# A change to a kernel

A Trainium2 kernel in Tile. Each change is traced through the code before it is run; then its result is given, and at the end why.

## The inputs

From the reference program:

~~~python
D_MODEL = 1024
BATCH = 1
SEQ = 1024
DEPTH = 1
D_MIX = D_MODEL
N_MIXERS = 4
GROUP_W = D_MIX // N_MIXERS
HEAD_DIM = 64
N_HEADS_GROUP = GROUP_W // HEAD_DIM
QK_SCALE = HEAD_DIM ** -0.5
POOL_WINDOWS = (2, 4, 8, 16)
POOL_CH = GROUP_W // len(POOL_WINDOWS)
MAX_WINDOW = 16
RWKV_DECAY_LORA = 64
RWKV_A_LORA = 64
RWKV_GATE_LORA = 128
RWKV_COLS = 3 * GROUP_W + RWKV_DECAY_LORA + RWKV_A_LORA + RWKV_GATE_LORA
RWKV_GN_EPS = 64e-5
GLA_GATE_LORA = 16
GLA_GATE_TAU = 16.0
GLA_COLS = 4 * GROUP_W + GLA_GATE_LORA
CHUNK = 64
D_IN = GROUP_W + 4 * GROUP_W + RWKV_COLS + GLA_COLS
D_FF = 2816
NORM_EPS = 1e-6
GATE_FLOOR = 1e-30
kernel_name = 'hymba_style_pool_hgrn2_rwkv7_gla_macaron'
_drawn_inputs = setup_inputs
def setup_inputs(seed: int = 0) -> dict:
    key = jax.random.key(seed)
    ks = jax.random.split(key, 32)
    f32 = jnp.float32
    L, D, G = DEPTH, D_MODEL, GROUP_W
    def dense(k, shape, fan_in):
        return jax.random.normal(k, shape, f32) * fan_in ** -0.5
    def gain(k, shape):
        return 1.0 + 0.1 * jax.random.normal(k, shape, f32)
    def small(k, shape, s):
        return s * jax.random.normal(k, shape, f32)
    return {
        'x': jax.random.normal(ks[0], (BATCH, SEQ, D), f32),
        'norm_ffn1': gain(ks[1], (L, D)),
        'ffn1_w_in': dense(ks[2], (L, D, 2 * D_FF), D),
        'ffn1_w_out': dense(ks[3], (L, D_FF, D), D_FF),
        'norm_mix': gain(ks[4], (L, D)),
        'w_in': dense(ks[5], (L, D, D_IN), D),
        'w_out': dense(ks[6], (L, D_MIX, D), D_MIX),
        'pool_w': dense(ks[7], (L, len(POOL_WINDOWS), POOL_CH, POOL_CH), POOL_CH),
        'pool_b': small(ks[8], (L, G), 0.01),
        'pool_scale': gain(ks[9], (L, G)),
        'hgrn_lb_logits': small(ks[10], (L, G), 0.5),
        'hgrn_norm': gain(ks[11], (L, G)),
        'rwkv_mu': jax.random.uniform(ks[12], (L, RWKV_COLS), f32),
        'rwkv_w0': jax.random.uniform(ks[13], (L, G), f32, -4.0, 0.0),
        'rwkv_w2': dense(ks[14], (L, RWKV_DECAY_LORA, G), RWKV_DECAY_LORA),
        'rwkv_a0': small(ks[15], (L, G), 0.5),
        'rwkv_a2': dense(ks[16], (L, RWKV_A_LORA, G), RWKV_A_LORA),
        'rwkv_g2': dense(ks[17], (L, RWKV_GATE_LORA, G), RWKV_GATE_LORA),
        'rwkv_k_k': 0.85 + small(ks[18], (L, G), 0.1),
        'rwkv_k_a': gain(ks[19], (L, G)),
        'rwkv_r_k': small(ks[20], (L, G), 0.1),
        'rwkv_ln_w': gain(ks[21], (L, G)),
        'rwkv_ln_b': small(ks[22], (L, G), 0.01),
        'gla_w2': dense(ks[23], (L, GLA_GATE_LORA, G), GLA_GATE_LORA),
        'gla_b': small(ks[24], (L, G), 0.5),
        'gla_norm': gain(ks[25], (L, G)),
        'norm_ffn2': gain(ks[26], (L, D)),
        'ffn2_w_in': dense(ks[27], (L, D, 2 * D_FF), D),
        'ffn2_w_out': dense(ks[28], (L, D_FF, D), D_FF),
        'norm_final': gain(ks[29], (D,)),
    }
def setup_inputs(seed=0):
    import zlib
    import numpy as np
    out = dict(_drawn_inputs(seed))
    spreads = {}
    factors = {'pool_b': 8.0, 'rwkv_w2': 2.848, 'rwkv_k_k': 29.744, 'rwkv_ln_b': 26.139}
    for name, (base, spread) in spreads.items():
        noise = np.random.default_rng([zlib.crc32(name.encode()), seed]).standard_normal(out[name].shape)
        drawn = base * np.exp(spread * noise) if base else spread * noise
        out[name] = __import__('jax').numpy.asarray(drawn.astype(out[name].dtype))
    for name, factor in factors.items():
        out[name] = (out[name] * factor).astype(out[name].dtype)
    return out
~~~

## The kernel

This version passes the check below. Parts that the changes do not touch are left out, as marked.

~~~python
import numpy as np
import concourse.bass as bass
import concourse.tile as tile
from concourse import mybir
from concourse.masks import make_identity
F32 = mybir.dt.float32
F32R = mybir.dt.float32r
U32 = mybir.dt.uint32
AF = mybir.ActivationFunctionType
ALU = mybir.AluOpType
AX = mybir.AxisListType
PSUM = bass.MemoryType.PSUM
DRAM = bass.MemoryType.DRAM
P = 128
D = 1024
T = 1024
H = 512
KT = D // P
DFF = 2816
FT = DFF // P
# ... lines 21 to 27 stand in the diff
LAT = dict(vt=1.0, prep=12.0, score=1.7, inv=24.0, m0=0.7, m1=0.8, m2=1.0, m3=1.0, m4=1.0, m5=1.0, ch1=0.8,
           ch2=0.9, ch3=1.1, gn=9.0, gn2=0.8, ga=3.0, fetch=4.0, hg=4.0, z=1.3, lv=1.0, kt=1.0, gs=2.8, go=6.0,
           pool=10.0, decay=2.9, rstd=1.5, consts=14.4, rs0=2.8, rs1=4.2)
C_HQ, C_HF, C_HI, C_HG = 256, 512, 768, 1024
# ... lines 32 to 36 left out
NV = sum(n for _, n in VEC)
GLA_LEVELS = (1, 2, 4, 8, 16, 32)
NCST = P + 64 * len(GLA_LEVELS) + 33
def const_table():
# ... lines 41 to 46 left out
    for i, m in enumerate(GLA_LEVELS):
# ... lines 48 to 56 left out
class PE:
    def __init__(self, tc):
        self.tc, self.nc, self.on, self.last, self.clk = tc, tc.nc, False, None, 0.0
    def _add(self, ins, us):
        if self.on:
            if self.last is not None:
                self.tc.add_manual_dep(ins.ins, self.last.ins.name,
# ... lines 64 to 74 left out
    def transpose(self, out, src, ident):
        n = 1
        for d in out.shape[1:]:
            n *= d
        return self._add(self.nc.tensor.transpose(out, src, ident), max(n * 0.85e-3, 0.03))
# ... lines 80 to 82 left out
class Trunk:
    def __init__(self, tc, ctx, A, out):
# ... lines 85 to 88 left out
        self.cp = ctx.enter_context(tc.tile_pool(name="const", bufs=1))
        self.wp = ctx.enter_context(tc.tile_pool(name="weights", bufs=2))
        self.xp = ctx.enter_context(tc.tile_pool(name="acts", bufs=16))
        self.mm = self.pg = self.px = ctx.enter_context(tc.tile_pool(name="ps", bufs=2, space=PSUM))
        self.flip = 0
        self.dp = ctx.enter_context(tc.tile_pool(name="dram", bufs=1, space=DRAM))
        cp = self.cp
        self.ident = cp.tile([P, P], F32, name="ident")
        make_identity(nc, self.ident)
# ... lines 98 to 107 left out
        nc.vector.memset(self.mhalf, -0.5)
    def wload(self, src, nk, c, splits=2):
        nc = self.nc
        raw = self.wp.tile([P, 1088], F32, name="wraw")
# ... lines 112 to 129 stand in the diff
    def acc3(self, out, pairs, more=False):
        for _ in self.steps3(out, pairs, more):
            pass
    def steps3(self, out, pairs, more=False):
        te = self.te
        n = len(pairs)
        kw = dict(skip_group_check=True) if more else {}
        for i, ((ah, al), (bh, bl)) in enumerate(pairs):
            te.matmul(out, lhsT=ah, rhs=bh, start=i == 0 and not more, stop=False, **kw)
# ... lines 139 to 141 left out
    def split(self, src, scale=None, t=None):
        nc = self.nc
        if t is None:
            t = self.xp.tile([P, 2 * H], F32R, name="xs", bufs=16)
        hi, lo = t[:, 0:H], t[:, H:2 * H]
        if scale is None:
            nc.scalar.copy(hi, src)
            nc.vector.tensor_tensor(lo, src, hi.bitcast(F32), op=ALU.subtract)
        else:
            nc.scalar.activation(hi, src, AF.Identity, scale=scale)
            nc.vector.scalar_tensor_tensor(lo, src, scale, hi.bitcast(F32), op0=ALU.mult, op1=ALU.subtract)
        return hi, lo
    def rtile(self, dt=F32):
        return self.xp.tile([P, 1024], dt, name="gr", bufs=7)
    def gtile(self, dt=F32):
        return self.xp.tile([P, 1024], dt, name="gg", bufs=1)
    def pairs(self):
# ... lines 159 to 174 left out
            t = wk.tile([P, H], F32, name="tmp")
# ... lines 176 to 178 left out
        for _ in self.rstd_steps(h):
            pass
    def rstd_steps(self, h):
        nc, te = self.nc, self.te
        ps = self.px.tile([P, H], F32, name="px")
# ... lines 184 to 190 left out
        pb = self.px.tile([P, H], F32, name="px")
# ... lines 192 to 194 left out
        rb = self.cp.tile([P, H], F32, name="rsb", bufs=2)
# ... lines 196 to 203 left out
    def load_x(self, wk, h, xin):
# ... lines 205 to 209 left out
        nc.vector.tensor_scalar(tok, ss, 1.0 / D, NORM_EPS, op0=ALU.mult, op1=ALU.add)
        nc.gpsimd.tensor_tensor(tok, tok, self.mhalf[:, 0:4], op=ALU.pow)
        pb = self.px.tile([P, H], F32, name="px")
        for j in range(4):
            te.matmul(pb[:, j * P:(j + 1) * P], lhsT=tok[:, j:j + 1].broadcast_to([P, P]), rhs=self.ident,
                      start=True, stop=True)
        rb = self.cp.tile([P, H], F32, name="rsb", bufs=2)
        nc.scalar.copy(rb, pb)
        xg = []
        for k in range(KT):
            ps = self.bank()
            for j in range(4):
                te.transpose(ps[:, j * P:(j + 1) * P], xin[j][:, k * P:(k + 1) * P], self.ident)
            t = wk.tile([P, H], F32, name="tmp")
            nc.vector.scalar_tensor_tensor(t, ps, self.v["g1"][:, k:k + 1], rb, op0=ALU.mult, op1=ALU.mult)
            if k % 2 == 0:
                r = wk.tile([P, 2 * H], F32, name="hx", bufs=3)
                self.xd[k // 2, h] = self.dp.tile([P, 2 * H], F32, name=f"xa{k // 2}_{h}")
            nc.scalar.copy(r[:, k % 2 * H:(k % 2 + 1) * H], ps)
            if k % 2:
                nc.sync.dma_start(self.xd[k // 2, h], r)
            xg.append(t)
        return xg
    def pair_weights(self, wk, w_in, p, off):
        wv = w_in.rearrange("(k p) f -> p k f", p=P)
        ra = self.wp.tile([P, 1088], F32, name="wraw")[:, :KT * P]
        rb = wk.tile([P, KT * P], F32, name="wrawb", bufs=2)
        for i, r in enumerate((ra, rb)):
            o = off + (2 * p + i) * P
            self.nc.sync.dma_start(r.rearrange("p (k c) -> p k c", c=P), wv[:, :, o:o + P])
        return ra, rb
    ORDER7 = (1, 2, 5, 7, 6, 3, 4)
    def left(self, wk, raw, corner=False):
# ... lines 243 to 268 stand in the diff
        b = {n: pool.tile([P, H], F32, name=n) for n, pool in
             (("mm", self.mm), ("pg", self.pg), ("px", self.px), ("pq", self.pq)) if n != "pg" or not corner}
        where = {1: "mm", 6: "mm", 2: "pg", 5: "px", 3: "px", 7: "pq", 4: "pq"}
        kept = {}
        if corner:
            kept[1] = self.tmp(wk)
            nc.sync.dma_start(kept[1], p1)
        def keep(n):
            kept[n] = self.tmp(wk)
            nc.scalar.copy(kept[n], b[where[n]])
        for n, w in zip(self.ORDER7[2 * corner:], self.left(wk, raw, corner)):
            ps = b[where[n]]
            self.acc3(ps, [(w[q], right[n][q]) for q in range(4)], more=n in (3, 4) or n == 6 and not corner)
            if n in (1, 5, 7) or n == 6 and not corner:
                keep(n)
            if n == 2:
                done(0, 0, ps, kept[1])
            elif n == 7:
                nc.gpsimd.tensor_tensor(kept[5], kept[5], kept[7], op=ALU.add)
                if corner:
                    nc.gpsimd.tensor_tensor(kept[5], kept[5], kept[1], op=ALU.add)
            elif n == 6:
                done(1, 1, ps, kept[5])
                if corner:
                    nc.vector.tensor_tensor(kept[1], ps, kept[1], op=ALU.add)
                    kept[6] = kept[1]
            elif n == 3:
                done(0, 1, ps, kept[6])
# ... lines 297 to 303 stand in the diff
            g = self.tmp(wk)
# ... lines 305 to 327 stand in the diff
            self.nc.sync.dma_start(d, x.bitcast(F32))
        put(1, b11)
        put(2, b21)
        t1 = self.sub(b12, b11, b11)
        put(5, t1)
        put(7, self.sub(b22, b12, b12))
        t2 = self.sub(b22, t1, t1)
        put(6, t2)
        put(3, b22)
        put(4, self.sub(b21, t2, t2))
    def put_h(self, u, f, h):
        self.hd[f, h] = self.dp.tile([P, H], F32, name=f"h{self.which}d{f}_{h}")
        self.nc.sync.dma_start(self.hd[f, h], u)
    def tmp(self, wk):
        if self.which == 1:
            return wk.tile([P, H], F32, name="tmp")
        if self.spare is None:
            self.turn = (self.turn + 1) % 8
            t = self.rtile() if self.turn else self.gtile()
            self.spare = t[:, H:2 * H]
            return t[:, 0:H]
        t, self.spare = self.spare, None
        return t
    def sub(self, x, y, out):
        self.nc.vector.tensor_tensor(out, x, y, op=ALU.subtract)
# ... lines 353 to 359 stand in the diff
        first.append(self.pair_weights(wk, w_in, 0, DFF))
        right = {n: [] for n in self.ORDER7}
        x0 = self.load_x(wk, 0, xin0)
        for k in range(KT):
            right[1 if k < 4 else 2].append(self.split(x0[k]))
        g, u = self.pair(wk, first, right, 0)
        for t in (g, g):
            next(t)
        x1 = self.load_x(wk, 1, xin1)
        for t in (u, u):
            next(t)
        T1 = [self.sub(x1[q], x0[q], x0[q]) for q in range(4)]
        right[5] = [self.split(t) for t in T1]
        next(g)
        next(u)
        T3 = [self.sub(x1[4 + q], x1[q], x1[q]) for q in range(4)]
        right[7] = [self.split(t) for t in T3]
        next(g)
        next(u)
        T2 = [self.sub(x1[4 + q], T1[q], T1[q]) for q in range(4)]
        right[6] = [self.split(t, t=self.rtile(F32R) if q < 3 else self.gtile(F32R)) for q, t in enumerate(T2)]
        next(g)
        next(u)
        right[3] = [self.split(x1[4 + q], t=self.rtile(F32R)) for q in range(4)]
        next(g)
        next(u)
        T4 = [self.sub(x0[4 + q], T2[q], T2[q]) for q in range(4)]
        right[4] = [self.split(t, t=wk.tile([P, 2 * H], F32R, name="xe", bufs=4)) for t in T4]
        for t in (g, u):
            for _ in t:
# ... lines 390 to 396 stand in the diff
        self.norm_new()
        for k in range(KT):
            for h in range(2):
                self.norm_tile(wk, gname, k, h)
    def norm_new(self):
        self.xs = [[None, None] for _ in range(KT)]
        self.rs, self.rt, self.sq = [None, None], [None, None], [None, None]
    def norm_tile(self, wk, gname, k, h):
        self.xs[k][h] = self.split(self.x[k, h], self.v[gname][:, k:k + 1])
# ... lines 406 to 412 stand in the diff
        raws = [self.pair_weights(wk, w_in, 0, o) for o in (0, DFF)]
        x0 = [self.x[k, 0] for k in range(KT)]
        x1 = [self.x[k, 1] for k in range(KT)]
        g, u = self.pair(wk, raws, right, 0, self.p1[0])
        def both():
            next(g)
            next(u)
# ... lines 420 to 424 left out
        right[5] = [self.split(t) for t in T1]
        both()
        for k in range(4, KT):
            norm(k)
        T3 = [self.sub(x1[4 + q], x1[q], x1[q]) for q in range(4)]
        right[7] = [self.split(t) for t in T3]
        both()
        T2 = [self.sub(x1[4 + q], T1[q], T1[q]) for q in range(4)]
        more = lambda: wk.tile([P, 2 * H], F32R, name="xe", bufs=12)
        right[6] = [self.split(t, t=more()) for t in T2]
        both()
        right[3] = [self.split(x1[4 + q], t=more()) for q in range(4)]
        both()
        T4 = [self.sub(x0[4 + q], T2[q], T2[q]) for q in range(4)]
        right[4] = [self.split(t, t=more()) for t in T4]
# ... lines 440 to 450 stand in the diff
        self.p1[p] = []
        got = []
        for o in (0, DFF):
            w = self.wload([(wv[:, :, o + 2 * p * P:o + (2 * p + 1) * P], 0, None)], KT, P)
            a, c = self.bank(), self.bank()
            self.acc3(a, [(w[q], self.right[1][q]) for q in range(4)])
            both = wk.tile([P, 2 * H], F32, name="hx", bufs=3)
            k1, t = both[:, 0:H], both[:, H:2 * H]
            nc.scalar.copy(k1, a)
            self.keep_p1(k1, p)
            self.acc3(c, [(w[4 + q], self.right[2][q]) for q in range(4)])
            nc.vector.tensor_tensor(t, c, k1, op=ALU.add)
            got.append(t)
        nc.scalar.activation(got[0], got[0], AF.Silu)
        nc.vector.tensor_tensor(got[1], got[1], got[0], op=ALU.mult)
        self.put_h(got[1], 2 * p, 0)
    def keep_p1(self, t, p):
# ... lines 468 to 521 stand in the diff
                    t = tmp()
                    nc.scalar.activation(t, ps, AF.Identity, scale=0.5)
                    return t
                def onto(t, ps):
# ... lines 526 to 546 stand in the diff
                        else:
# ... lines 548 to 554 stand in the diff
                    else:
# ... lines 556 to 602 stand in the diff
                es.append(wk.tile([P, 2 * H], F32, name="xe", bufs=12))
            return es[-1][:, q % 2 * H:(q % 2 + 1) * H]
        self.etile = etile
        spare = []
        def tmp():
            if not spare:
# ... lines 609 to 654 stand in the diff
        self.final_norm(wk, 7, acc[7])
    def final_sum(self, wk, tt, c, a):
        if c == 0:
            self.ss[tt] = wk.tile([P, 2], F32, name="fss", bufs=8)
        t = wk.tile([P, 2 * H], F32, name="hx", bufs=3)[:, 0:H]
        self.nc.scalar.activation(t, a, AF.Square, accum_out=self.ss[tt][:, c:c + 1])
    def final_norm(self, wk, tt, a):
        nc = self.nc
        ss = self.ss[tt]
        r = wk.tile([P, 1], F32, name="frs", bufs=2)
        nc.gpsimd.tensor_tensor(r, ss[:, 0:1], ss[:, 1:2], op=ALU.add)
# ... lines 666 to 673 stand in the diff
        A, tc, nc = self.A, self.tc, self.nc
        with tc.tile_pool(name="f1", bufs=16) as wk:
            with tc.tile_pool(name="pq", bufs=2, space=PSUM) as self.pq:
                self.ffn1_in(wk, A["ffn1_w_in"][0])
# ... lines 678 to 682 left out
        with tc.tile_pool(name="f2", bufs=2) as wk:
            with tc.tile_pool(name="pq", bufs=2, space=PSUM) as self.pq:
                self.ffn2_in(wk, A["ffn2_w_in"][0])
                self.ffn2_out(wk, A["ffn2_w_out"][0])
    def mixers(self):
        tc = self.tc
        with tc.tile_pool(name="mc", bufs=1) as mc, tc.tile_pool(name="mx", bufs=2) as mx, \
                tc.tile_pool(name="po", bufs=1, space=PSUM) as po, \
                tc.tile_pool(name="py", bufs=1, space=PSUM) as py:
            self.mc, self.mx, self.po, self.py = mc, mx, po, py
            self.spill()
            self.pd, self.stored, self.xe, self.xl, self.hd, self.p1, self.which = {}, {}, {}, {}, {}, {}, 2
            self.plan()
            self.weave()
            self.w_out()
    def weave(self):
        te = self.te
        te.on, te.last, te.clk = True, None, 0.0
        consts = self.mix_consts()
        next(consts)
        self.threads = [Thread(self.rstd_steps(0), LAT["rs0"]), Thread(self.rstd_steps(1), LAT["rs1"]), Thread(self.ysplit()), Thread(consts, LAT["consts"]), Thread(self.rwkv()), Thread(self.gates())]
        dense = self.dense_stream()
        while True:
# ... lines 706 to 714 left out
        te.on = False
    def step(self, t):
# ... lines 717 to 732 left out
        for i, (_, body) in enumerate(jobs):
# ... lines 734 to 736 left out
    def plan(self):
        nc, v, mx = self.nc, self.v, self.mx
        on = {}
# ... lines 740 to 743 left out
                s = mx.tile([P, 528], F32, name="raw", bufs=2)[:, :H]
# ... lines 745 to 748 left out
            s = mx.tile([P, 528], F32, name="raw", bufs=2)[:, :H]
# ... lines 750 to 758 left out
        def plain(key, c0, post=None, hs=(0, 1)):
# ... lines 760 to 866 left out
        self.xd = {}
# ... lines 868 to 881 left out
    def fetch(self, tag, *key, bufs=4):
        t = self.mx.tile([P, H], F32, name=tag, bufs=bufs)
        self.nc.sync.dma_start(t, self.pd[key])
        return t
# ... lines 886 to 890 left out
    def wtok(self, c0, ga):
# ... lines 892 to 894 left out
        for kh in range(2):
            ks = slice(kh * 4, kh * 4 + 4)
            src = [(wv[:, ks, c0:c0 + 256], 0, 256)]
# ... lines 898 to 902 left out
        ps = self.mm.tile([P, H], F32, name="mm")
        yield from self.steps3(ps, [(w[k], self.xs[k][h]) for k in range(KT)])
        return ps
    def dense_p(self, w, key, hs, post=None):
# ... lines 907 to 913 left out
    def dense_mixed(self, w, j, key, hs, post=None):
        nc = self.nc
        for h in hs:
            ps = yield from self.dense(w, h)
            raw = self.mx.tile([P, 528], F32, name="raw", bufs=2)
# ... lines 919 to 930 left out
    def dense_tok(self, w, key, ga, hs):
        nc, te = self.nc, self.te
        n = 256 + (16 if ga is not None else 0)
        for h in hs:
            v = [self.stile().rearrange("p (j c) -> p j c", j=4) for _ in range(2)]
            gt = self.mx.tile([P, 4, 16], F32, name="gat", bufs=2) if ga is not None else None
            for j in range(4):
# ... lines 938 to 940 left out
                for pr in range(2):
                    nc.scalar.activation(v[pr][:, j], ps[:, pr * P:(pr + 1) * P], AF.Identity,
                                         scale=self.rt[h][:, j:j + 1])
# ... lines 944 to 951 left out
        ps = self.px.tile([P, H], F32, name="px")
        for j in range(4):
            te.transpose(ps[0:16, j * P:(j + 1) * P], gt[:, j], self.ident)
        g = self.mx.tile([P, 528], F32, name="raw", bufs=2)
# ... lines 956 to 959 left out
            ps = self.px.tile([P, H], F32, name="px")
            te.matmul(ps, lhsT=self.glaw[0:16, pr * P:(pr + 1) * P], rhs=g[0:16, :H], start=True, stop=True)
            l = self.mx.tile([P, 528], F32, name="raw", bufs=2)[:, :H]
# ... lines 963 to 975 left out
    def rwkv_unit(self, pr, h):
# ... lines 977 to 985 left out
        ps = self.px.tile([P, H], F32, name="px")
        te.matmul(ps, lhsT=self.w2a2[0:64, cs], rhs=wa[0:64], start=True, stop=True)
        sg = self.ttile()
        nc.scalar.activation(sg[:, :H], ps, AF.Sigmoid, bias=col("w0"))
        ps = self.px.tile([P, H], F32, name="px")
        te.matmul(ps, lhsT=self.w2a2[64:128, cs], rhs=wa[64:128], start=True, stop=True)
# ... lines 992 to 1005 left out
        ps = self.px.tile([P, H], F32, name="px")
# ... lines 1007 to 1030 left out
        ps = self.px.tile([P, H], F32, name="px")
# ... lines 1032 to 1042 left out
        for c2 in range(4):
            ps = self.px.tile([P, 4, P], F32, name="px")
            hd = c2 // 2
# ... lines 1046 to 1062 left out
            ps = self.px.tile([P, 4, P], F32, name="px")
# ... lines 1064 to 1067 left out
        ps = self.px.tile([P, H], F32, name="px")
# ... lines 1069 to 1075 left out
        ps = self.py.tile([P, H], F32, name="py")
# ... lines 1077 to 1155 left out
        ps = self.px.tile([P, H], F32, name="px")
        te.matmul(ps, lhsT=self.g2[:, cs], rhs=xg, start=True, stop=True)
        nc.scalar.copy(t[:, :H], ps)
        yield LAT["gn2"]
        ps = self.px.tile([P, H], F32, name="px")
# ... lines 1161 to 1164 left out
    def inverse(self, Ak):
# ... lines 1166 to 1182 left out
        xd = self.dp.tile([64, 16, 16], F32, name="xd", bufs=2)
# ... lines 1184 to 1194 left out
            ps = self.px.tile([P, H], F32, name="px")
# ... lines 1196 to 1200 left out
        ps = self.px.tile([P, H], F32, name="px")
# ... lines 1202 to 1208 left out
        ps = self.px.tile([P, H], F32, name="px")
# ... lines 1210 to 1221 left out
        ps = self.px.tile([P, 16, 32], F32, name="px")
# ... lines 1223 to 1226 left out
        ps = self.px.tile([P, 16, 32], F32, name="px")
# ... lines 1228 to 1231 left out
        ps = self.px.tile([P, 16, 32], F32, name="px")
# ... lines 1233 to 1242 left out
    def attend(self, pr, h, q, k, la, V, S):
# ... lines 1244 to 1254 left out
        def queries(i):
            m, nb, qv, kv, cv = views(i)
# ... lines 1257 to 1267 left out
        ps = self.px.tile([P, H], F32, name="px")
# ... lines 1269 to 1274 left out
        for i, m in enumerate(levels):
            m, nb, qv, kv, cv = views(i)
# ... lines 1277 to 1291 left out
        ps = self.pg.tile([P, 4, P], F32, name="pg")
# ... lines 1293 to 1297 left out
        ps = self.pg.tile([P, H], F32, name="pg")
# ... lines 1299 to 1310 left out
        for hd in range(2):
# ... lines 1312 to 1337 left out
        ps = self.pg.tile([P, H], F32, name="pg")
        for j in range(4):
            te.transpose(ps[:, j * P:(j + 1) * P], o[:, j * P:(j + 1) * P], self.ident)
        nc.vector.tensor_tensor(gate, ps, gate, op=ALU.mult)
# ... lines 1342 to 1395 left out
    def dense_pool(self, wt, tl, hs):
        nc, mx = self.nc, self.mx
        for h in hs:
            ps = yield from self.dense(wt, h)
            raw = mx.tile([P, 528], F32, name="raw", bufs=2)
# ... lines 1401 to 1409 left out
            src, lo = raw, 0
            done = {}
            for ps_, sh in seq:
# ... lines 1413 to 1418 left out
                src = dst
# ... lines 1420 to 1432 left out
        ps = self.px.tile([P, H], F32, name="px")
        te.matmul(ps, lhsT=self.pw[:, tl], rhs=w, start=True, stop=True)
# ... lines 1435 to 1451 left out
    def wout_early(self, w, n):
# ... lines 1453 to 1457 left out
        x = self.mx.tile([P, 528], F32, name="raw", bufs=2)[:, :H]
        nc.sync.dma_start(x, self.xd[n // 2, 0][:, n % 2 * H:(n % 2 + 1) * H])
        ps = self.mm.tile([P, H], F32, name="mm")
        yield from self.steps3(ps, [(w[k], self.ys[k]) for k in self.ORDER])
        nc.vector.tensor_tensor(x, ps, x, op=ALU.add)
        self.xe[n] = self.dp.tile([P, H], F32, name=f"xe{n}")
# ... lines 1464 to 1474 left out
    def corner_sum(self, w, p):
        nc = self.nc
        t, b = [], []
        for o in (0, 4):
            b.append(self.mm.tile([P, H], F32, name="mm"))
# ... lines 1480 to 1482 left out
        for ps in b:
# ... lines 1484 to 1489 left out
        self.p1[p] = []
        t = yield from self.corner_sum(w, p)
        self.eg = self.mx.tile([P, 528], F32, name="raw", bufs=2)[:, :H]
# ... lines 1493 to 1497 left out
    def w_out(self):
# ... lines 1499 to 1505 left out
        self.right = {1: [], 2: []}
        self.sq[1] = None
        for n in range(KT):
# ... lines 1509 to 1513 left out
            self.acc3(ps, [(w[k], ys[k]) for k in self.ORDER])
            nc.vector.tensor_tensor(x, ps, x, op=ALU.add)
            self.xl[n] = self.dp.tile([P, H], F32, name=f"xl{n}")
            nc.sync.dma_start(self.xl[n], x)
# ... lines 1518 to 1526 left out
            self.right[1 + n // 4].append(self.split(x0))
        self.rstd(1)
def host_layout(inp):
    f = lambda n: np.ascontiguousarray(inp[n])
    col = lambda a: np.ascontiguousarray(np.asarray(a).reshape(-1, P).T)
    src = {"g1": "norm_ffn1", "gm": "norm_mix", "g2": "norm_ffn2", "mu": "rwkv_mu", "pool_b": "pool_b",
# ... lines 1533 to 1535 left out
    arr = {"vec": np.concatenate([col(inp[src[n]]) for n, _ in VEC], axis=1)}
    arr["cst"] = const_table()
    arr["msk"] = arr["cst"][:, P:P + 64 * len(GLA_LEVELS)].astype(np.int32).view(np.uint32)
    arr["norm_final"] = np.asarray(inp["norm_final"]).reshape(1, D)
    for n in ("x", "ffn1_w_in", "ffn1_w_out", "w_in", "w_out", "pool_w", "rwkv_w2", "rwkv_a2", "rwkv_g2",
              "rwkv_ln_w", "gla_w2", "ffn2_w_in", "ffn2_w_out"):
        arr[n] = f(n)
    return {k: np.ascontiguousarray(v) for k, v in arr.items()}
def kernel(**inputs):
    from contextlib import ExitStack
# ... lines 1546 to 1552 stand in the diff
        arrays[f"in_{n}"] = a
    out = nc.dram_tensor("out", (1, T, D), F32, kind="ExternalOutput").ap()
    with tile.TileContext(nc) as tc, ExitStack() as ctx:
        Trunk(tc, ctx, A, out).run()
    r = _run(nc, [arrays], core_ids=[0])
    return r.results[0]["out"]
~~~

## The check

Each version is built for the chip and then run in the instruction-level simulator with its race detector on. The run must end, and the outputs must be finite and agree with the reference within bounds. A version can fail by a data race, a semaphore race, a deadlock, NaN or inf, wrong values, a read of memory that it has not written, or a refusal by the build. The simulator fills memory that was never written with NaN and refuses most reads of bytes that still belong to an earlier tile. Tile gives a tile its slot at its first write; tiles of one tag take their slots in the order in which the code first writes them, while other ready work may be reordered; a deadlock over slots is found when the kernel is built.

## Change 1, to the kernel above

~~~diff
--- before.py
+++ after.py
@@ -21,7 +21,9 @@
 NORM_EPS = 1e-6
 GN_EPS = 64e-5
 GATE_FLOOR = 1e-30
-CORNERS, MORE, STRASSEN, URGENT = 4, 2, 9, 80
+CORNERS, MORE, URGENT = 4, 4, 80
+PLAIN = {1: FT // 2 - 1, 2: 0}
+ORDER2 = (0, 1, 8, 2, 3, 9, 4, 5, 6, 7, 10)
 RC = float(np.exp(-0.5))
 JOBS = ("wa rkv0 gv gqk0 gqk1 hi rkv1 hfq0 gg0 hfq1 gg1 xg hg0 hg1 pool0 pool1",
         "wa rkv0 gv gg0 gqk0 gqk1 rkv1 hfq0 hfq1 hi gg1 xg hg0 hg1 pool0 pool1")
@@ -112,18 +114,15 @@
         rv = raw[:, :nk * c].rearrange("p (k c) -> p k c", c=c)
         for ap, off, n in src:
             nc.sync.dma_start(rv[:, :, off:off + (n or c)], ap)
-        step = nk // splits
-        res = []
+        hi, lo = self.wtiles()
+        n = nk * c // splits
         for s in range(splits):
-            hi = self.wp.tile([P, 544], F32R, name="whi", bufs=4)
-            lo = self.wp.tile([P, 544], F32R, name="wlo", bufs=4)
-            sl = slice(s * step * c, (s + 1) * step * c)
-            n = step * c
-            nc.scalar.copy(hi[:, :n], raw[:, sl])
-            nc.vector.tensor_tensor(lo[:, :n], raw[:, sl], hi[:, :n].bitcast(F32), op=ALU.subtract)
-            for j in range(step):
-                res.append((hi[:, j * c:(j + 1) * c], lo[:, j * c:(j + 1) * c]))
-        return res
+            sl = slice(s * n, (s + 1) * n)
+            nc.scalar.copy(hi[:, sl], raw[:, sl])
+            nc.vector.tensor_tensor(lo[:, sl], raw[:, sl], hi[:, sl].bitcast(F32), op=ALU.subtract)
+        return [(hi[:, j * c:(j + 1) * c], lo[:, j * c:(j + 1) * c]) for j in range(nk)]
+    def wtiles(self):
+        return self.wp.tile([P, 1088], F32R, name="whi", bufs=2), self.wp.tile([P, 1088], F32R, name="wlo", bufs=2)
     def bank(self):
         self.flip ^= 1
         return self.mm.tile([P, H], F32, name="mm" if self.flip else "pg")
@@ -243,26 +242,24 @@
         nc = self.nc
         ra, rb = raw
         a11, a12, a21, a22 = ra[:, 0:H], ra[:, H:2 * H], rb[:, 0:H], rb[:, H:2 * H]
-        def add(x, y, op):
-            t = wk.tile([P, H], F32, name="wsum", bufs=3)
-            nc.vector.tensor_tensor(t, x, y, op=op)
-            return t
-        def halves(a):
-            hi = self.wp.tile([P, 544], F32R, name="whi", bufs=4)
-            lo = self.wp.tile([P, 544], F32R, name="wlo", bufs=4)
-            nc.scalar.copy(hi[:, :H], a)
-            nc.vector.tensor_tensor(lo[:, :H], a, hi[:, :H].bitcast(F32), op=ALU.subtract)
-            return [(hi[:, j * P:(j + 1) * P], lo[:, j * P:(j + 1) * P]) for j in range(4)]
+        def operands(a, n):
+            hi, lo = self.wtiles()
+            nc.scalar.copy(hi[:, :n * H], a)
+            nc.vector.tensor_tensor(lo[:, :n * H], a, hi[:, :n * H].bitcast(F32), op=ALU.subtract)
+            for o in range(0, n * H, H):
+                yield [(hi[:, o + j * P:o + (j + 1) * P], lo[:, o + j * P:o + (j + 1) * P]) for j in range(4)]
         if not corner:
-            yield halves(a11)
-            yield halves(a12)
-        s1 = add(a21, a22, ALU.add)
-        yield halves(s1)
-        s2 = add(s1, a11, ALU.subtract)
-        yield halves(add(a11, a21, ALU.subtract))
-        yield halves(s2)
-        yield halves(add(a12, s2, ALU.subtract))
-        yield halves(a22)
+            yield from operands(ra[:, 0:2 * H], 2)
+        s13 = wk.tile([P, 2 * H], F32, name="wsum", bufs=2)
+        s24 = wk.tile([P, 2 * H], F32, name="wsum", bufs=2)
+        s1, s3, s2, s4 = s13[:, 0:H], s13[:, H:2 * H], s24[:, 0:H], s24[:, H:2 * H]
+        nc.vector.tensor_tensor(s1, a21, a22, op=ALU.add)
+        nc.vector.tensor_tensor(s3, a11, a21, op=ALU.subtract)
+        yield from operands(s13, 2)
+        nc.vector.tensor_tensor(s2, s1, a11, op=ALU.subtract)
+        nc.vector.tensor_tensor(s4, a12, s2, op=ALU.subtract)
+        yield from operands(s24, 2)
+        yield from operands(rb[:, H:2 * H], 1)
     def seven(self, wk, raw, right, done, p1=None):
         nc = self.nc
         corner = p1 is not None
@@ -297,7 +294,7 @@
             elif n == 4:
                 done(1, 0, ps, kept[6])
             yield
-    def pair(self, wk, raws, right, p, p1=(None, None)):
+    def pair(self, wk, raws, right, p, p1=(None, None), keep=None):
         nc = self.nc
         gate, us = {}, {}
         def gated(i, h, ps, other):
@@ -305,23 +302,29 @@
             nc.vector.tensor_tensor(g, ps, other, op=ALU.add)
             nc.scalar.activation(g, g, AF.Silu)
             gate[i, h] = g
+        plain = p == PLAIN[self.which]
         def up(i, h, ps, other):
             u = us[i, h] = self.tmp(wk)
             nc.vector.tensor_tensor(u, ps, other, op=ALU.add)
             nc.vector.tensor_tensor(u, u, gate[i, h], op=ALU.mult)
-            if p >= STRASSEN:
+            if plain and keep is None:
                 self.put_h(u, 2 * p + i, h)
+            elif plain:
+                keep[i, h] = self.split(u)
         def ups():
-            if p1[0] is not None and p < STRASSEN:
+            if p1[0] is not None and not plain:
                 us[0, 0] = self.tmp(wk)
                 nc.sync.dma_start(us[0, 0], self.hd[2 * p, 0])
             yield from self.seven(wk, raws[1], right, up, p1[1])
-            if p < STRASSEN:
-                self.put_seven(wk, us, p)
+            if not plain:
+                self.put_seven(wk, us, p, keep)
         return self.seven(wk, raws[0], right, gated, p1[0]), ups()
-    def put_seven(self, wk, us, p):
+    def put_seven(self, wk, us, p, keep):
         b11, b12, b21, b22 = us[0, 0], us[0, 1], us[1, 0], us[1, 1]
         def put(n, t):
+            if keep is not None:
+                keep[p, n] = self.split(t)
+                return
             x = wk.tile([P, 2 * H], F32R, name="hx", bufs=3)
             self.split(t, t=x)
             d = self.hs[p, n] = self.dp.tile([P, 2 * H], F32, name=f"hs{self.which}_{p}_{n}")
@@ -353,7 +356,7 @@
         return out
     def ffn1_in(self, wk, w_in):
         nc = self.nc
-        self.xd, self.hd, self.hs, self.which = {}, {}, {}, 1
+        self.xd, self.hd, self.hs, self.kept, self.which = {}, {}, {}, {}, 1
         xin0 = self.fetch_x([wk.tile([P, D], F32, name="xe", bufs=4) for _ in range(4)], 0)
         first = [self.pair_weights(wk, w_in, 0, 0)]
         xin1 = self.fetch_x([self.rtile() for _ in range(4)], 1)
@@ -390,7 +393,7 @@
                 pass
         for p in range(1, FT // 2):
             raws = [self.pair_weights(wk, w_in, p, o) for o in (0, DFF)]
-            for t in self.pair(wk, raws, right, p):
+            for t in self.pair(wk, raws, right, p, keep=self.kept if p == PLAIN[1] else None):
                 for _ in t:
                     pass
     def norm_operands(self, wk, gname):
@@ -406,7 +409,7 @@
         self.sumsq_add(wk, h, self.x[k, h])
     def ffn2_in(self, wk, w_in):
         nc = self.nc
-        self.which, self.spare, self.turn, self.hs = 2, None, 0, {}
+        self.which, self.spare, self.turn, self.hs, self.kept = 2, None, 0, {}, {}
         right = self.right
         for p in range(CORNERS, CORNERS + MORE):
             self.corner(wk, w_in, p)
@@ -440,11 +443,19 @@
         for t in (g, u):
             for _ in t:
                 pass
-        for p in range(1, FT // 2):
+        for p in ORDER2[1:]:
             raws = [self.pair_weights(wk, w_in, p, o) for o in (0, DFF)]
-            for t in self.pair(wk, raws, right, p, self.p1.get(p, (None, None))):
-                for _ in t:
-                    pass
+            last = p == FT // 2 - 1
+            g, u = self.pair(wk, raws, right, p, self.p1.get(p, (None, None)), self.kept if last else None)
+            for _ in g:
+                pass
+            if last:
+                for n in self.ORDER7:
+                    t = self.xp.tile([P, 2 * H], F32R, name="xs", bufs=16)
+                    self.fetch_hs(t, p - 1, n)
+                    self.kept[p - 1, n] = (t[:, 0:H], t[:, H:2 * H])
+            for _ in u:
+                pass
     def corner(self, wk, w_in, p):
         nc = self.nc
         wv = w_in.rearrange("(k p) f -> p k f", p=P)
@@ -468,54 +479,66 @@
         d = self.dp.tile([P, H], F32, name=f"p1_{p}_{len(self.p1[p])}")
         self.nc.sync.dma_start(d, t)
         self.p1[p].append(d)
-    def out_seven(self, wk, w_out, slot, tmp):
+    def fetch_hs(self, t, p, n):
+        self.tc.keep_in_program_order(self.nc.sync.dma_start(t.bitcast(F32), self.hs[p, n]))
+    def ahead(self, slot, pairs):
+        hs = {}
+        def steps():
+            for n in self.ORDER7:
+                for r, p in enumerate(pairs):
+                    t = slot()
+                    self.fetch_hs(t, p, n)
+                    hs[n, r] = (t[:, 0:H], t[:, H:2 * H])
+                    yield
+        return hs, steps()
+    def out_seven(self, wk, w_out, slot, tmp, blocks, hs, early, before=None, after=None):
         nc = self.nc
         wo = w_out.rearrange("(f p) d -> p f d", p=P)
         E = [None] * 4
-        blocks = [(0, STRASSEN % 2)] if STRASSEN % 2 else []
-        blocks += [(b, 2) for b in range(STRASSEN % 2, STRASSEN, 2)]
-        def weights(b0, nb, q):
+        nb, n = 2, 2 * P
+        two = lambda t: t[:, :2 * n].rearrange("p (j r c) -> p j r c", j=2, c=P)
+        def fetch(b0, q):
             raw = self.wp.tile([P, 1088], F32, name="wraw")[:, :nb * 512]
-            nc.sync.dma_start(raw.rearrange("p (f c) -> p f c", c=256),
-                              wo[:, 2 * b0:2 * b0 + 2 * nb, q * 256:(q + 1) * 256])
+            self.tc.keep_in_program_order(nc.sync.dma_start(
+                raw.rearrange("p (f c) -> p f c", c=256), wo[:, 2 * b0:2 * b0 + 2 * nb, q * 256:(q + 1) * 256]))
+            return raw
+        def weights(raw):
             a = raw.rearrange("p (r j i c) -> p i j r c", j=2, i=2, c=P)
-            n = nb * P
-            two = lambda t: t[:, :2 * n].rearrange("p (j r c) -> p j r c", j=2, c=P)
-            def halves(src, m):
-                hi = self.wp.tile([P, 544], F32R, name="whi", bufs=4)
-                lo = self.wp.tile([P, 544], F32R, name="wlo", bufs=4)
-                v = lambda t: two(t) if m == 2 else two(t)[:, 0]
+            def halves(src, m, at, tiles):
+                hi, lo = [t[:, at:at + m * n] for t in tiles]
+                v = lambda t: t.rearrange("p (j r c) -> p j r c", j=m, c=P)
                 nc.scalar.copy(v(hi), src)
                 nc.vector.tensor_tensor(v(lo), src, v(hi).bitcast(F32), op=ALU.subtract)
                 return [[(hi[:, k * n + r * P:k * n + (r + 1) * P], lo[:, k * n + r * P:k * n + (r + 1) * P])
                          for r in range(nb)] for k in range(m)]
-            yield from halves(a[:, 0], 2)
-            s13 = wk.tile([P, H], F32, name="wsum", bufs=3)
-            s24 = wk.tile([P, H], F32, name="wsum", bufs=3)
+            tiles = self.wtiles()
+            yield from halves(a[:, 0], 2, 0, tiles)
+            s = wk.tile([P, 2 * H], F32, name="wsum", bufs=2)
+            s13, s24 = s[:, 0:H], s[:, H:2 * H]
             s1, s3, s2, s4 = two(s13)[:, 0], two(s13)[:, 1], two(s24)[:, 0], two(s24)[:, 1]
             nc.vector.tensor_tensor(s1, a[:, 1, 0], a[:, 1, 1], op=ALU.add)
             nc.vector.tensor_tensor(s3, a[:, 0, 0], a[:, 1, 0], op=ALU.subtract)
-            yield from halves(two(s13), 2)
+            yield from halves(two(s13), 2, 2 * n, tiles)
             nc.vector.tensor_tensor(s2, s1, a[:, 0, 0], op=ALU.subtract)
             nc.vector.tensor_tensor(s4, a[:, 0, 1], s2, op=ALU.subtract)
-            yield from halves(two(s24), 2)
-            yield from halves(a[:, 1, 1], 1)
-        i = 0
-        for b0, nb in blocks:
-            hs = {}
-            for n in self.ORDER7:
-                for r in range(nb):
-                    t = slot(i)
-                    i += 1
-                    nc.sync.dma_start(t.bitcast(F32), self.hs[b0 + r, n])
-                    hs[n, r] = (t[:, 0:H], t[:, H:2 * H])
-            if b0 == 0:
-                self.load_acc()
-            last = b0 + nb == STRASSEN
+            tiles = self.wtiles()
+            yield from halves(two(s24), 2, 0, tiles)
+            yield from halves(a[:, 1, 1:2], 1, 2 * n, tiles)
+        for i, b0 in enumerate(blocks):
+            last = i == len(blocks) - 1
+            nhs, load = ({}, iter(())) if last else self.ahead(slot, (blocks[i + 1], blocks[i + 1] + 1))
+            done = 0
             for q in range(4):
+                if i == 0 and before is not None:
+                    before(q)
+                raw = fetch(b0, q)
+                while done < (early * (q + 1) // 3 if q < 3 else 99):
+                    done += 1
+                    if next(load, self) is self:
+                        done = 99
                 na, nb_ = 2 * q, 2 * q + 1
                 x = self.x
-                b = {n: pool.tile([P, H], F32, name=n) for n, pool in
+                b = {n_: pool.tile([P, H], F32, name=n_) for n_, pool in
                      (("mm", self.mm), ("pg", self.pg), ("px", self.px), ("pq", self.pq))}
                 where = {1: "mm", 6: "mm", 2: "pg", 5: "px", 3: "px", 7: "pq", 4: "pq"}
                 def half(ps):
@@ -526,21 +549,21 @@
                     nc.vector.scalar_tensor_tensor(t, ps, 0.5, t, op0=ALU.mult, op1=ALU.add)
                 def plus(t, y, eng=nc.gpsimd):
                     eng.tensor_tensor(t, t, y, op=ALU.add)
-                for n, w in zip(self.ORDER7, weights(b0, nb, q)):
-                    ps = b[where[n]]
-                    self.acc3(ps, [(w[r], hs[n, r]) for r in range(nb)], more=n in (3, 4, 6))
-                    if n == 1:
+                for m, w in zip(self.ORDER7, weights(raw)):
+                    ps = b[where[m]]
+                    self.acc3(ps, [(w[r], hs[m, r]) for r in range(nb)], more=m in (3, 4, 6))
+                    if m == 1:
                         p1 = half(ps)
-                    elif n == 2:
+                    elif m == 2:
                         onto(x[na, 0], ps)
                         plus(x[na, 0], p1)
-                    elif n == 5:
+                    elif m == 5:
                         p5 = half(ps)
-                    elif n == 7:
+                    elif m == 7:
                         p7 = half(ps)
                         plus(p5, p7)
                         plus(x[nb_, 1], p5)
-                    elif n == 6:
+                    elif m == 6:
                         if E[q] is None:
                             E[q] = self.etile(wk, q)
                             nc.scalar.activation(E[q], ps, AF.Identity, scale=0.5)
@@ -548,7 +571,7 @@
                             onto(E[q], ps)
                         if last:
                             plus(x[nb_, 1], E[q])
-                    elif n == 3:
+                    elif m == 3:
                         onto(x[na, 1], ps)
                         if last:
                             plus(x[na, 1], E[q])
@@ -556,47 +579,51 @@
                         onto(x[nb_, 0], ps)
                         if last:
                             plus(x[nb_, 0], E[q], nc.vector)
+                    if last and q == 3 and after is not None:
+                        after(m)
+            hs = nhs
     def ffn1_out(self, wk, w_out):
-        nc = self.nc
+        nc, tc = self.nc, self.tc
         wo = w_out.rearrange("(f p) d -> p f d", p=P)
         self.x = self.pairs()
-        def load_acc():
-            for k2 in range(KT // 2):
-                for h in range(2):
-                    self.x[2 * k2, h]
-                    nc.sync.dma_start(self.x["t", k2, h], self.xd[k2, h])
-        self.load_acc = load_acc
         self.etile = lambda wk, q: wk.tile([P, H], F32, name="tmp")
-        def slot(i):
-            if i % 14 < 11:
-                return self.xp.tile([P, 2 * H], F32R, name="xs", bufs=16)
-            return wk.tile([P, 2 * H], F32R, name="xe", bufs=4)
-        self.out_seven(wk, w_out, slot, lambda: wk.tile([P, H], F32, name="tmp"))
-        def h_tile(f, h):
-            t = wk.tile([P, H], F32, name="tmp")
-            nc.sync.dma_start(t, self.hd[f, h])
-            return self.split(t)
-        b0, nb = 2 * STRASSEN, FT - 2 * STRASSEN
-        hs = [[h_tile(f, h) for h in range(2)] for f in range(b0, b0 + nb)]
+        count = [0]
+        def slot():
+            i = count[0]
+            count[0] += 1
+            if i % 14 in (5, 12, 13):
+                return wk.tile([P, 2 * H], F32R, name="xe", bufs=4)
+            return self.xp.tile([P, 2 * H], F32R, name="xs", bufs=16)
+        f0 = 2 * PLAIN[1]
+        hs, load = self.ahead(slot, (0, 1))
+        def wraw(n):
+            raw = self.wp.tile([P, 1088], F32, name="wraw")[:, :512]
+            tc.keep_in_program_order(nc.sync.dma_start(raw.rearrange("p (f c) -> p f c", c=256),
+                                                       wo[:, f0:f0 + 2, n * P:(n + 2) * P]))
+            return raw
         for n in range(0, KT, 2):
-            w = self.wload([(wo[:, b0:b0 + nb, n * P:(n + 2) * P], 0, None)], nb, 256)
+            raw = wraw(n)
+            for h in range(2):
+                self.x[n, h]
+                tc.keep_in_program_order(nc.sync.dma_start(self.x["t", n // 2, h], self.xd[n // 2, h]))
+            for _ in range(4):
+                next(load, None)
+            hi, lo = self.wtiles()
+            nc.scalar.copy(hi[:, :512], raw)
+            nc.vector.tensor_tensor(lo[:, :512], raw, hi[:, :512].bitcast(F32), op=ALU.subtract)
             for c in range(2):
                 for h in range(2):
                     ps = self.bank()
-                    self.acc3(ps, [((w[f][0][:, c * P:(c + 1) * P], w[f][1][:, c * P:(c + 1) * P]), hs[f][h])
-                                   for f in range(nb)])
+                    o = lambda i: slice(i * 256 + c * P, i * 256 + (c + 1) * P)
+                    self.acc3(ps, [((hi[:, o(i)], lo[:, o(i)]), self.kept[i, h]) for i in range(2)])
                     x = self.x[n + c, h]
                     nc.vector.scalar_tensor_tensor(x, ps, 0.5, x, op0=ALU.mult, op1=ALU.add)
+        self.out_seven(wk, w_out, slot, lambda: wk.tile([P, H], F32, name="tmp"), (0, 2, 4, 6, 8), hs, 6)
     def ffn2_out(self, wk, w_out):
-        nc = self.nc
+        nc, tc = self.nc, self.tc
         wo = w_out.rearrange("(f p) d -> p f d", p=P)
         self.ss = {}
         self.x = self.pairs()
-        def load_acc():
-            for n in range(KT):
-                for h in range(2):
-                    nc.sync.dma_start(self.x[n, h], (self.xl if h else self.xe)[n])
-        self.load_acc = load_acc
         es = []
         def etile(wk, q):
             if q % 2 == 0:
@@ -609,46 +636,55 @@
                 t = wk.tile([P, 2 * H], F32, name="hx", bufs=3)
                 spare.extend((t[:, H:2 * H], t[:, 0:H]))
             return spare.pop()
-        def slot(i):
-            if i % 14 < 9:
-                return self.xp.tile([P, 2 * H], F32R, name="xs", bufs=16)
-            return wk.tile([P, 2 * H], F32R, name="xe", bufs=12)
-        self.out_seven(wk, w_out, slot, tmp)
-        gf = wk.tile([P, D], F32, name="xe", bufs=12)
+        count = [0]
+        def slot():
+            i = count[0]
+            count[0] += 1
+            if 2 <= i % 28 < 12:
+                return wk.tile([P, 2 * H], F32R, name="xe", bufs=12)
+            return self.xp.tile([P, 2 * H], F32R, name="xs", bufs=16)
+        def load_acc(q):
+            for n in (2 * q, 2 * q + 1):
+                for h in range(2):
+                    tc.keep_in_program_order(nc.sync.dma_start(self.x[n, h], (self.xl if h else self.xe)[n]))
+        acc = [[None, None] for _ in range(8)]
+        tiles = {}
+        def token_major(tt, c):
+            h, j = tt // 4, tt % 4
+            if c == 0:
+                tiles[tt] = wk.tile([P, D], F32, name="xe", bufs=12)
+            ps = self.px.tile([P, H], F32, name="px")
+            for k in range(4):
+                nc.tensor.transpose(ps[:, k * P:(k + 1) * P], self.x[c * 4 + k, h][:, j * P:(j + 1) * P], self.ident)
+            acc[tt][c] = tiles[tt][:, c * H:(c + 1) * H]
+            nc.scalar.copy(acc[tt][c], ps)
+        def after(m):
+            i = self.ORDER7.index(m)
+            token_major(i, 0)
+            if i == 6:
+                token_major(7, 0)
+        f0 = 2 * PLAIN[2]
+        p0 = FT // 2 - 2
+        hs = {(n, r): self.kept[p0 + r, n] for n in self.ORDER7 for r in range(2)}
+        self.out_seven(wk, w_out, slot, tmp, (p0, 1, 3, 5, 7), hs, 12, load_acc, after)
+        gf = wk.tile([P, D], F32, name="wrawb", bufs=2)
         nc.scalar.dma_start(gf, self.A["norm_final"].broadcast_to([P, D]))
         self.gf = gf
-        acc = [[None, None] for _ in range(8)]
-        def token_major(h):
-            for j in range(4):
-                tile_ = wk.tile([P, D], F32, name="xe", bufs=12)
-                for c in range(2):
-                    ps = self.px.tile([P, H], F32, name="px")
-                    for k in range(4):
-                        nc.tensor.transpose(ps[:, k * P:(k + 1) * P], self.x[c * 4 + k, h][:, j * P:(j + 1) * P],
-                                            self.ident)
-                    t = tile_[:, c * H:(c + 1) * H]
-                    nc.scalar.copy(t, ps)
-                    acc[h * 4 + j][c] = t
         def h_tile(f, h):
             t = tmp()
             nc.sync.dma_start(t, self.hd[f, h])
             return self.split(t)
-        def out_tile(tt, c, hs, w):
-            h, j = tt // 4, tt % 4
-            ps = self.bank()
-            self.acc3(ps, [((hs[f][h][0][:, j * P:(j + 1) * P], hs[f][h][1][:, j * P:(j + 1) * P]), w[f])
-                           for f in range(len(w))])
-            nc.vector.scalar_tensor_tensor(acc[tt][c], ps, 0.5, acc[tt][c], op0=ALU.mult, op1=ALU.add)
-        b0, nb = 2 * STRASSEN, FT - 2 * STRASSEN
-        hs = [[h_tile(f, h) for h in range(2)] for f in range(b0, b0 + nb)]
-        token_major(0)
-        token_major(1)
+        hp = [[h_tile(f, h) for h in range(2)] for f in (f0, f0 + 1)]
         for c in range(2):
-            w = []
-            for f in range(0, nb, 2):
-                w += self.wload([(wo[:, b0 + f:b0 + f + 2, c * H:(c + 1) * H], 0, None)], 2, H)
+            w = self.wload([(wo[:, f0:f0 + 2, c * H:(c + 1) * H], 0, None)], 2, H, 1)
             for tt in range(8):
-                out_tile(tt, c, hs, w)
+                h, j = tt // 4, tt % 4
+                if c == 0:
+                    token_major(tt, 1)
+                ps = self.bank()
+                self.acc3(ps, [((hp[f][h][0][:, j * P:(j + 1) * P], hp[f][h][1][:, j * P:(j + 1) * P]), w[f])
+                               for f in range(2)])
+                nc.vector.scalar_tensor_tensor(acc[tt][c], ps, 0.5, acc[tt][c], op0=ALU.mult, op1=ALU.add)
                 self.final_sum(wk, tt, c, acc[tt][c])
                 if c == 1 and tt > 0:
                     self.final_norm(wk, tt - 1, acc[tt - 1])
@@ -666,8 +702,13 @@
         nc.gpsimd.tensor_scalar(r, r, 1.0 / D, NORM_EPS, op0=ALU.mult, op1=ALU.add)
         nc.gpsimd.tensor_tensor(r, r, self.mhalf[:, 0:1], op=ALU.pow)
         for c in range(2):
-            fin = nc.vector.scalar_tensor_tensor(a[c], a[c], r, self.gf[:, c * H:(c + 1) * H], op0=ALU.mult, op1=ALU.mult)
-            self.tc.keep_in_program_order(fin)
+            g = self.gf[:, c * H:(c + 1) * H]
+            if c == 0 or tt == 7:
+                self.tc.keep_in_program_order(
+                    nc.vector.scalar_tensor_tensor(a[c], a[c], r, g, op0=ALU.mult, op1=ALU.mult))
+            else:
+                nc.scalar.activation(a[c], a[c], AF.Identity, scale=r)
+                nc.gpsimd.tensor_tensor(a[c], a[c], g, op=ALU.mult)
             eng = nc.sync if c == 0 else nc.scalar
             eng.dma_start(self.out[0, tt * P:(tt + 1) * P, c * H:(c + 1) * H], a[c])
     def run(self, mix=True):
@@ -1546,7 +1587,7 @@
     import concourse.bacc as _bacc
     from concourse.bass_utils import run_bass_kernel_spmd as _run
     arr = host_layout({k: np.asarray(v) for k, v in inputs.items()})
-    nc = _bacc.Bacc("TRN2", target_bir_lowering=False, num_devices=1)
+    nc = _bacc.Bacc("TRN2", target_bir_lowering=False, num_devices=1, dynamic_dma_scratch_size=8192)
     A, arrays = {}, {}
     for n, a in arr.items():
         A[n] = nc.dram_tensor(f"in_{n}", a.shape, mybir.dt.from_np(a.dtype), kind="ExternalInput").ap()
~~~

### Trace

1. Hunks in order.
- Constants: `MORE` goes 2 to 4, `STRASSEN` goes; `PLAIN = {1: 10, 2: 0}`; `ORDER2` orders the ffn2 pairs.
- `wload`/`wtiles`: tags `whi`, `wlo` go from [P,544]x4 to [P,1088]x2.
- `left`: operands are split two at a time; `wsum` becomes [P,1024]x2.
- `pair`/`put_seven`: the `keep` dict holds split operands in tag `xs` (bufs 16).
- `ffn1_in`: pair 10 keeps four `xs` tiles.
- `ffn2_in`: runs `ORDER2`; prefetches pair 9 into `xs`.
- `fetch_hs`, `ahead`, `out_seven`: prefetch of the next block on the sync queue with `keep_in_program_order`.
- `ffn1_out`: plain pair first, slots `xs`/`xe`.
- `ffn2_out`: new `slot`, `load_acc(q)`, `after` hook with `px` transposes, `gf` in `wrawb`.
- `final_norm`: half the scaling moves to ScalarE and GpSimd.
- `Bacc`: `dynamic_dma_scratch_size=8192`.

2. Space per partition. `whi`: 4x2176 = 2x4352 = 8704 B, unchanged; `wlo` likewise. `wsum`: 3x2048 = 6144 B becomes 2x4096 = 8192 B, +2 KiB in `f1` and `f2`. The scratch is set to 8192 B against the 16 KiB that the Trainium skill page "SBUF — State Buffer" reserves. The total cannot be formed. The printed DMAs are on sync and scalar.

3. `left` with two `whi` slots. In ffn1 pair 0, g and u interleave: g takes slot A (n=1,2), u takes B. g's `s13` operands need A, whose readers g1, g2 are already issued; `keep(1)` and `done` precede on ScalarE and VectorE. u's take B after u1, u2. Each later tile replaces one whose matmuls are earlier in program order. `wsum`: g writes `s13` in step 5, `s24` in step 6; u the same. Order of first writes: g.s13, u.s13, g.s24, u.s24. g.s24 is the third tile of a two-slot tag, and its first write is `tensor_tensor(s2, s1, a11)`, which reads `s1` inside g.s13.

4. Does that write find a slot? Live `wsum` tiles at that point are g.s13 and u.s13. g.s13 is read by the very write to g.s24, so it cannot be freed first. u.s13 is read by `operands(s13, 2)` and then by u's `tensor_tensor(s2, s1, a11)`, which is the first write of u.s24. u.s24 also needs a slot, and it is fourth in tag order, after g.s24.

5. The interleaving is confirmed by running `ffn1_in`. `g, u = self.pair(wk, first, right, 0)`; `next(g)` twice covers n=1,2; `next(u)` twice the same. After `right[5]`: `next(g)` advances `left` past `operands(ra...)`, creates `s13`, `s24`, writes `s1`, `s3`, runs n=5. `next(u)` does the same on u's tiles. After `right[7]`: n=7 for both, the second yield of `operands(s13, 2)`, no new writes. After `right[6]`: `next(g)` writes g's `s2`. So both `s13` tiles are written before either `s24`.

6. The cycle in full, with `bufs=2`:
- slot 0: g.s13, released only after g's `s2` write;
- slot 1: u.s13, released only after u's `s2` write;
- g's `s2` write needs a free slot for g.s24;
- u's `s2` write needs a free slot for u.s24.
Neither write can start, in any order. A slot is given at the first write, so the early `tile()` call of `s24` reserves nothing. The constant is checked against the old code: `wsum` had bufs 3 with order g.s1, u.s1, then g.s2 (third slot), g's `a11-a21` temporary. In the old code `s2 = add(s1, a11)` came in step 7, and g.s1 died with it, which freed a slot for the temporary; that temporary died after its `halves`; u.s2 then took it while g.s2 and u.s1 were live. Three slots sufficed there because a third existed; now two live sources fill both.

7. Could the tag be wider than two? Both uses in pool `f1` read `name="wsum", bufs=2`: `left` and `weights` in `out_seven`. `g` and `u` receive the same `wk` through `self.seven(wk, raws[0]...)` and `self.seven(wk, raws[1]...)`. An explicit `name` fixes the tag, so all four tiles share two slots. No line separates them.

8. `ffn2_in` has the same shape: `both()` calls `next(g)`, `next(u)`. With `corner` true, `ORDER7[2:]` starts at n=5: g.s13, u.s13, then g.s24 at n=6. The same cycle forms in `f2`. For pairs p>=1 g runs to its end before u, so g.s13 and g.s24 fill the two slots and free them; those trips close.

9. Remaining places, briefly. `ffn2_in` last pair: `right` holds `xs` tiles for n=1,2,5,7, that is 16. After g of pair 10, seven prefetches need `xs` slots. Pair 10 has no entry in `self.p1` if corners cover 0..7, so its u reads `right[1]` and `right[2]`. The prefetch DMAs then stall until u's matmuls free those: n=1 frees 4, n=2 frees 4, enough for 7. u's `raws` were issued before them on the sync queue, and `ups` issues no DMA there when `p1[0]` is None. `put_seven` then takes 7 more: 14 of 16. `put` splits `t1` before `sub(b22, t1, t1)` overwrites it; tile tracking orders that read first.

10. `ffn1_out`: 4 kept `xs` plus 11 of the first 14 slots gives 15; `xe` takes indices 5, 12, 13. Four trips of 4 `next(load, None)` cover all 14 fetches. `o(i)` for i=1, c=1 is 384:512, inside `hi[:, :512]`. Blocks (0,2,4,6,8) cover pairs 0..9, plain pair 10 covers f=20,21.

11. `out_seven` prefetch with `early=6`: 2, 4, 6 fetches in all by q=0,1,2, the rest at q=3. Block 0 live: 11 `xs`, 3 `xe`. Indices 14..18 take 5 `xs` (16), index 19 takes the fourth `xe`. At q=3 the rest follow `fetch(b0, 3)` and stall until q=3 matmuls release slots. `nhs` is filled before the next block reads it. `wsum` is a single tile per q here.

12. `ffn2_out`: blocks (9,1,3,5,7) cover pairs 9,10 and 1..8; pair 0 is plain through `put_h` and `h_tile` for f=0,1. `after` allocates `px` tiles while `b["px"]` is live through m=3; with two slots one is left to rotate. `self.x[0..3]` is final after q=1 of the last block. In `final_norm`, GpSimd works on SBUF tiles `a[c]` and `gf`, and `scale=r` is a [P,1] operand; both are legal.

13. Weighing. The `wsum` cycle of steps 4 to 7 arises in the first pair of ffn1, does not depend on schedule, and is a slot deadlock found when the kernel is built. The unknown SBUF total (+2 KiB per pool, offset by the smaller scratch) could refuse the build but is only possible. The later prefetch counts close. The version is expected to fail by deadlock over the two `wsum` slots.

Verdict before the run: it deadlocks (chance of passing: 4 in 100).

### Result

The version deadlocked.

~~~text
DeadlockException: Deadlock detected!
Tile wraw_701 (needed by I-703, InstDMACopy from kernel.py::238) is waiting for a slot of tag 'wraw' (without tag= or offset=, a tile's tag is its name) of pool 'weights' (bufs=2); all of that tag's slots are held by wraw_106, wraw_94.
Tile wrawb_702 (needed by I-704, InstDMACopy from kernel.py::238) is waiting for a slot of tag 'wrawb' (without tag= or offset=, a tile's tag is its name) of pool 'f1' (bufs=2); all of that tag's slots are held by wrawb_107, wrawb_95.
Tile wsum_415 (needed by I-520, InstTensorTensor from kernel.py::259) is waiting for a slot of tag 'wsum' (without tag= or offset=, a tile's tag is its name) of pool 'f1' (bufs=2); all of that tag's slots are held by wsum_414, wsum_436.
If the tiles on a line above must be live at the same time, raise bufs= for their tag or give some of them another tag.
  line 1596, in kernel: with tile.TileContext(nc) as tc, ExitStack() as ctx:
~~~

## Trying a fix

Step 6 found this cycle: wsum_415 is g's `s24`, wanted by I-520, while wsum_414 (g's `s13`) and wsum_436 (u's `s13`) hold both slots. The `wraw` and `wrawb` lines follow from it. Each `left` needs one slot; reusing `s13` supplies that without more SBUF.

~~~diff
--- before.py
+++ after.py
@@ -252,5 +252,5 @@
             yield from operands(ra[:, 0:2 * H], 2)
         s13 = wk.tile([P, 2 * H], F32, name="wsum", bufs=2)
-        s24 = wk.tile([P, 2 * H], F32, name="wsum", bufs=2)
+        s24 = s13
         s1, s3, s2, s4 = s13[:, 0:H], s13[:, H:2 * H], s24[:, 0:H], s24[:, H:2 * H]
         nc.vector.tensor_tensor(s1, a21, a22, op=ALU.add)
~~~

Each `left` now holds one `wsum` tile, so g and u fit two slots, in `f1` and in `f2`. The values of `s1` and `s3` are split before `s2` and `s4` overwrite them, and Tile orders those writes after the reads. Equal input and output addresses suit the elementwise subtraction. No space is added, but the later prefetches have not yet been tested by a build; their counts close, so a pass is likely. Chance of passing: 84 in 100.

The patched version passed the check.

The run confirms that one `wsum` tile for each `left` closes the cycle and that the scratch and pool sizes build; it was a check run, not one on a chip. The patch cures the fault. It gives up a separate tile for `s24`: the writes of `s2` and `s4` now wait for the split of `s13` to have read its values. The reuse in `f2` passed in the same run and was not tested alone.

## Why change 1 failed

Tile gives a slot at a tile's first write, and a tile that this write reads cannot be released before it. With both slots of a tag held by tiles that pending first writes of the same tag read, no schedule exists, and moving the `tile()` call of `s24` alone changes nothing. Before the change `bufs=3` left g's `s2` a slot beside g's and u's `s1`.

On a chip. The build stops while the instructions are being ordered, so no program exists and nothing reaches a chip.

The trace in hindsight. The trace's forecast was right, and steps 4 to 6 decided it. Step 6 also reads the old code rightly: g's temporary took g.s1's slot and u.s2 took the temporary's. After that, u's temporary could take u.s1's. Step 8's second cycle, in `f2`, is not shown by the message; the patched version removes it too, since both pools run the same `left`. The space doubt of steps 2 and 13 is settled for the patched version, which keeps 2x4096 = 8192 B for `wsum` and builds. Step 9's condition that corners cover pairs 0 to 7 is printed for pairs 4 to 7 (`range(CORNERS, CORNERS + MORE)`) and rests on left-out lines for pairs 0 to 3.

To carry over. When a change lowers `bufs` of a tag or changes which of its tiles live together, list the first writes in code order. At each, count the tiles of the tag that cannot be released before it: those that the write itself reads, and those with a later read or write that must wait for it. These and the new tile must fit in `bufs`. Here two live sources and one destination need three slots, unless the destination is written in place over a source whose other readers come earlier.
